# A change to a kernel

A Trainium2 kernel in raw Bass. Each change is traced through the code before it is run; then its result is given, and at the end why.

## The inputs

From the reference program:

~~~python
D_MODEL = 1024
BATCH = 1
SEQ = 128
DEPTH = 2
DEC_BATCH = 1
DEC_SEQ = 512
PAST_LEN = 128
GRID_W = 64
HEAD_DIM = 64
ATTN_WIDTH = D_MODEL // 2
ATTN_HEADS = ATTN_WIDTH // HEAD_DIM
ATTN_KV_HEADS = ATTN_HEADS // 4
ATTN_GROUP = ATTN_HEADS // ATTN_KV_HEADS
KV_WIDTH = ATTN_KV_HEADS * HEAD_DIM
HG_WIDTH = D_MODEL // 4
HG_DK = 64
HG_DV = 64
HG_HEADS = HG_WIDTH // HG_DK
FT_WIDTH = D_MODEL // 4
FT_CH = 64
FT_GROUPS = FT_WIDTH // FT_CH
MIX_WIDTH = ATTN_WIDTH + HG_WIDTH + FT_WIDTH
IN_WIDTH = ATTN_WIDTH + 2 * KV_WIDTH + 5 * HG_WIDTH + FT_WIDTH
IN_SPLITS = (
    ATTN_WIDTH,
    ATTN_WIDTH + KV_WIDTH,
    ATTN_WIDTH + 2 * KV_WIDTH,
    ATTN_WIDTH + 2 * KV_WIDTH + HG_WIDTH,
    ATTN_WIDTH + 2 * KV_WIDTH + 2 * HG_WIDTH,
    ATTN_WIDTH + 2 * KV_WIDTH + 3 * HG_WIDTH,
    ATTN_WIDTH + 2 * KV_WIDTH + 4 * HG_WIDTH,
    ATTN_WIDTH + 2 * KV_WIDTH + 5 * HG_WIDTH,
)
N_GROUPS = 4
EXPERTS_PER_GROUP = 4
N_EXPERTS = N_GROUPS * EXPERTS_PER_GROUP
~~~

The reference program's inputs, by name, type and shape:

~~~text
x_prompt: float32 [1, 128, 1024]
x_sample: float32 [1, 512, 1024]
cache_k: float32 [1, 2, 128, 2, 64]
cache_v: float32 [1, 2, 128, 2, 64]
state_fwd: float32 [1, 2, 4, 64, 64]
state_bwd: float32 [1, 2, 4, 64, 64]
c: float32 [1, 1024]
c_ctx: float32 [1024]
w_ada: float32 [2, 1024, 6144]
b_ada: float32 [2, 6144]
norm1_w: float32 [2, 1024]
norm2_w: float32 [2, 1024]
w_in: float32 [2, 1024, 2304]
q_norm_w: float32 [2, 64]
k_norm_w: float32 [2, 64]
hg_lb: float32 [2, 2, 256]
hg_norm_w: float32 [2, 64]
w_ft: float32 [2, 4, 64, 64]
w_out: float32 [2, 1024, 1024]
w_gr: float32 [2, 1024, 4]
b_gr: float32 [2, 4]
w_er: float32 [2, 1024, 16]
b_er: float32 [2, 16]
w_gate: float32 [2, 16, 1024, 256]
w_up: float32 [2, 16, 1024, 256]
w_down: float32 [2, 16, 256, 1024]
~~~

## The kernel

This version passes the check below. Parts that the changes do not touch are left out, as marked.

~~~python
from contextlib import ExitStack
import concourse.bass as bass
from concourse import mybir
ALU = mybir.AluOpType
ACT = mybir.ActivationFunctionType
AX_X = mybir.AxisListType.X
F32 = mybir.dt.float32
F32R = mybir.dt.float32r
I32 = mybir.dt.int32
U8 = mybir.dt.uint8
P = 128
D = 1024
KC = D // P
DEPTH = 2
NP, NS = 128, 512
TOK = NP + NS
TT = TOK // P
GROUPS = ((0, 0, NP), (1, NP, TOK))
HD = 64
CH = 64
NCH = TOK // CH
PROMPT_CH = NP // CH
HALVES = (32, 16, 8, 4, 2, 1)
# ... lines 24 to 26 left out
MT = (TOPK * TOK + NE * (P - 1)) // P
# ... lines 28 to 34 left out
ADA_HALF, IN_ITEMS, OUT_ITEMS = 12, 9, 4
# ... lines 36 to 42 left out
def weight_stream():
# ... lines 44 to 64 stand in the diff
def samples(l, i):
# ... lines 66 to 73 stand in the diff
    c["ident"] = np.eye(P, dtype=np.float32)
# ... lines 75 to 77 left out
    c["blockones"] = bo
    c["ones"] = np.ones((P, P), np.float32)
    rot = np.zeros((P, P), np.float32)
# ... lines 81 to 94 left out
    half = 32
    inv = (1.0 / (np.float32(10000.0) ** (np.arange(0, half, 2, dtype=np.float32) / np.float32(half)))).astype(np.float32)
    t = np.arange(NS)
    row, col = (t // 64).astype(np.float32), (t % 64).astype(np.float32)
    cosT, sinT = np.zeros((P, NS), np.float32), np.zeros((P, NS), np.float32)
# ... lines 100 to 102 left out
        cosT[p], sinT[p] = np.cos(ang), np.sin(ang)
# ... lines 104 to 108 left out
        both = np.stack([np.cos(a) * s, np.sin(a) * s], 0)
        return both.reshape(2, n // P, P, n).transpose(2, 0, 1, 3).astype(np.float32).copy()
    c["dft_s"], c["dft_p"] = dft(NS), dft(NP)
    lvl = np.zeros((P, 2, len(HALVES), P), np.float32)
# ... lines 113 to 123 left out
    c["tileno"] = tn
# ... lines 125 to 146 left out
AFTER = {1: ("gate", 0), 2: ("gate", 1), 3: ("gate", 2), 4: ("gate", 3), 6: ("silu", 0), 7: ("silu", 1),
# ... lines 148 to 153 left out
def build_program(nc, A, C, outs):
    y_prompt, y_sample, o_ck, o_cv, o_sf, o_sb = outs
    ctx = ExitStack()
    with ctx:
        def sb(name, shape, dt=F32):
            return ctx.enter_context(nc.sbuf_tensor(name, shape, dt))
        def sem(name):
            return ctx.enter_context(nc.semaphore(name))
        K = {n: sb("c_" + n, list(C[n].shape), U8 if n == "lvl" else F32) for n in CONSTS}
        ident, blockones, ones, rot, tri = (K[n] for n in ("ident", "blockones", "ones", "rot", "tri"))
# ... lines 164 to 168 left out
        pT = sb("pT", [P, 15, TOK])
        pT_flat = pT[:, :, :].rearrange("p k t -> p (k t)")
        v_tok = sb("v_tok", [P, TT, P])
# ... lines 172 to 178 stand in the diff
        omlb = sb("omlb", [P, DEPTH, 4])
        eps_t = sb("eps_t", [P, 1])
        ckT = sb("ckT", [P, DEPTH, P])
        cv_tok = sb("cv_tok", [P, DEPTH, P])
        wr = sb("wr", [P, DEPTH, KC, NEG + NE])
        br = sb("br", [1, DEPTH, NEG + NE])
        wft = sb("wft", [P, DEPTH, 2, P])
# ... lines 186 to 192 stand in the diff
        scr = sb("scr", [P, 12, TOK])
        scr_flat = scr[:, :, :].rearrange("p k t -> p (k t)")
        st = sb("st", [P, 3, 8])
# ... lines 196 to 202 left out
        S = hT_flat[:, 0:9 * P].rearrange("p (n v) -> p n v", v=P)
        aT = hT_flat[:, 1280:2560].rearrange("p (n v) -> p n v", v=P)
        kk = hT_flat[:, 2560:2560 + 2 * TOK].rearrange("p (b t) -> p b t", b=2)
        lvl_f = pT_flat[:, 0:2 * len(HALVES) * P].rearrange("p (d i t) -> p d i t", d=2, t=P)
# ... lines 207 to 218 left out
        ps = ctx.enter_context(nc.psum_tensor("ps", [P, 8 * 512], F32))
        def bank(b, n=512, off=0):
            return ps[:, b * 512 + off:b * 512 + off + n]
# ... lines 222 to 228 stand in the diff
        xt_ps = sem("xt_ps"); xt_act = sem("xt_act"); xt_dve = sem("xt_dve")
        par_ps = sem("par_ps"); par_sb = sem("par_sb")
        cond_e = sem("cond_e"); cond_ok = sem("cond_ok"); lb_d = sem("lb_d"); lb_e = sem("lb_e")
        mods_ok = sem("mods_ok")
        nsq = sem("nsq"); nsum = sem("nsum"); nrs = sem("nrs"); nscaled = sem("nscaled"); h_ok = sem("h_ok")
        proj_ps = sem("proj_ps"); proj_act = sem("proj_act"); proj_dve = sem("proj_dve")
        qsq = sem("qsq"); qsum = sem("qsum"); qrs = sem("qrs"); qnorm = sem("qnorm")
        qrot = sem("qrot"); qcos = sem("qcos"); qk_ok = sem("qk_ok")
        ck_ps = sem("ck_ps"); ck_sb = sem("ck_sb"); cache_out = sem("cache_out"); ko_sb = sem("ko_sb"); rt_e = sem("rt_e")
        sc_ps = sem("sc_ps"); sc_max = sem("sc_max"); sc_exp = sem("sc_exp"); sc_inv = sem("sc_inv"); sc_norm = sem("sc_norm")
        pt_ps = sem("pt_ps"); pc_ps = sem("pc_ps"); pt_act = sem("pt_act"); pt_dve = sem("pt_dve"); pc_act = sem("pc_act"); av_ps = sem("av_ps"); av_sb = sem("av_sb")
        sl_e = sem("sl_e"); sl_ok = sem("sl_ok")
        gt_in = sem("gt_in"); gt_e = sem("gt_e"); gt_den = sem("gt_den"); gt_ln = sem("gt_ln"); gt_ok = sem("gt_ok")
        dk_d = sem("dk_d"); dk_e = sem("dk_e"); dk_ok = sem("dk_ok")
        lv_d = sem("lv_d"); lv_e = sem("lv_e"); lv_ok = sem("lv_ok")
        g_ps = sem("g_ps"); lone_ps = sem("lone_ps"); dg_in = sem("dg_in"); g_used = sem("g_used"); s_ok = sem("s_ok")
        inter_ps = sem("inter_ps"); intra_ps = sem("intra_ps")
        on_sq = sem("on_sq"); on_sum = sem("on_sum"); on_rs = sem("on_rs"); on_ok = sem("on_ok")
        state_out = sem("state_out")
        f_ab = sem("f_ab"); f_abs = sem("f_abs"); f_z = sem("f_z"); f_zs = sem("f_zs"); f_o = sem("f_o"); f_os = sem("f_os")
        op_ps = sem("op_ps"); x_mid = sem("x_mid")
        lgt_ps = sem("lgt_ps"); lgt_sb = sem("lgt_sb"); lg_ps = sem("lg_ps"); lg_sb = sem("lg_sb"); rt_m = sem("rt_m"); rk_ps = sem("rk_ps"); rt_ok = sem("rt_ok")
        hr_ps = sem("hr_ps"); hr_sb = sem("hr_sb"); hr_out = [sem(f"hr_out{i}") for i in range(2)]
        tb_in = sem("tb_in"); tb_ps = sem("tb_ps"); tb_ok = sem("tb_ok")
        xg_in = [sem(f"xg_in{i}") for i in range(XB)]; xg_ps = sem("xg_ps"); xk_act = sem("xk_act"); xk_dve = sem("xk_dve")
        w_used = sem("w_used"); gu_s = sem("gu_s"); hid_ok = sem("hid_ok")
        dn_sb = sem("dn_sb"); y_out = [sem(f"y_out{i}") for i in range(2)]
# ... lines 256 to 262 stand in the diff
        landed, slot_total = [], [0] * RING
# ... lines 264 to 266 left out
        def free_slot(eng, n):
            kind, l, i = STREAM[n]
            if kind == "ada":
                eng.wait_ge(ada_ps, l * 2 * ADA_HALF + i + 1)
# ... lines 271 to 274 left out
            else:
                eng.wait_ge(w_used, EXPERT_NTH[kind, l, i])
        def multiplied(eng, kind, l, i):
            eng.wait_ge(w_used, EXPERT_NTH[kind, l, i])
# ... lines 279 to 285 left out
                eng.wait_ge(x_new, KC * TT * l)
# ... lines 287 to 297 stand in the diff
                return slot(n), slot_in[n % RING]
            experts = [None, None]
            for n, (kind, l, i) in enumerate(STREAM):
                dst, s = next_item(n)
                cols = dst.rearrange("p (k n) -> p k n", k=KC)
                if kind == "ada":
                    sp.dma_start(cols, A["w_ada"][l].rearrange("(k p) n -> p k n", p=P)[:, :, 256 * i:256 * i + 256]).then_inc(s, 16)
                elif kind == "in":
                    w_in = A["w_in"][l].rearrange("(k p) n -> p k n", p=P)
                    c0 = IN_ORDER[i]
                    if c0 < 2:
                        view = dst.rearrange("p (k c b j) -> p k c b j", k=KC, c=2, b=2)
                        for b in range(2):
                            for c in range(2):
                                at = 256 * b + 128 * c0 + 64 * c
                                sp.dma_start(view[:, :, c, b, :], w_in[:, :, at:at + 64]).then_inc(s, 16)
# ... lines 314 to 323 left out
                else:
                    if kind == "gate":
                        if i == 0:
                            sp.wait_ge(rt_ok, l + 1)
                        experts[i % 2] = sp.value_load(tile_e[0:1, i:i + 1], min_val=0, max_val=NE - 1)
                    name = {"gate": "w_gate", "up": "w_up", "down": "w_down"}[kind]
                    w = A[name][l, bass.ds(experts[i % 2], 1)]
                    if kind == "down":
# ... lines 332 to 337 stand in the diff
            all_of(sp, y_out, DEPTH - 1, MT, 16)
            sp.wait_ge(fin_out, 16 * TT)
# ... lines 340 to 342 left out
            def seq(ins):
                steps[0] += 1
                ins.then_inc(pool_step, 1)
                pool.wait_ge(pool_step, steps[0])
# ... lines 347 to 367 left out
                    nc.gpsimd.tensor_tensor(scr[:, 2 + i % 2, 0:NS], pT[:, c, NP:], K["cosT"][:], ALU.mult).then_inc(qcos, 1)
# ... lines 369 to 428 left out
        def _(act):
            steps = [0]
            def seq(ins):
                steps[0] += 1
                ins.then_inc(act_step, 1)
                act.wait_ge(act_step, steps[0])
            def A_(out, in_, f, **kw):
                return nc.scalar.activation(out, in_, f, **kw)
# ... lines 437 to 457 left out
            A_(csc[:, 0, :], par[:, PA_COND:PA_COND + 16], ACT.Exp, scale=-1.0).then_inc(cond_e, 1)
            act.wait_ge(lb_d, 1)
            A_(lbt[:, 1, :], lbt[:, 0, :], ACT.Exp).then_inc(lb_e, 1)
            A_(lbt[:, 3, :], lbt[:, 2, :], ACT.Exp).then_inc(lb_e, 1)
            for t in range(TT):
# ... lines 463 to 469 stand in the diff
                        act.wait_ge(nsum, n0 + k - 1)
                    if which == 0:
                        x_whole(act, l)
                    else:
                        act.wait_ge(x_mid, l * 2 * KC + 2 * (k + 1))
                    A_(scr[:, k % 2, :], xT[:, k, :], ACT.Square).then_inc(nsq, 1)
                act.wait_ge(nsum, n0 + KC)
                rs = scr[:, 2, :]
# ... lines 478 to 495 stand in the diff
                n = 4 * l + i
                act.wait_ge(gt_in, 2 * (n + 1))
                for j in range(2):
                    A_(scr[:, 2 + j, :], scr[:, 4 + j, :], ACT.Exp).then_inc(gt_e, 1)
                act.wait_ge(gt_den, n + 1)
                A_(scr[:, 6, :], scr[:, 7, :], ACT.Ln).then_inc(gt_ln, 1)
                if l > 0:
                    A_(scr[:, 8, :], scr[:, 9, :], ACT.Ln).then_inc(gt_ln, 1)
            def silu(l, i):
# ... lines 505 to 508 left out
                A_(scr[:, i % 2, :], pT[:, GATE_CHUNKS[i], :], ACT.Exp, scale=-1.0).then_inc(sl_e, 1)
            def qk(l, i):
# ... lines 511 to 516 left out
                evacuated(l, 8 if c == 4 else 10 + c)
                act.wait_ge(sl_ok, 4 * (l + 1))
                A_(r, pT[:, c, :], ACT.Square).then_inc(qsq, 1)
                act.wait_ge(qsum, n + 1)
# ... lines 521 to 532 stand in the diff
                        dst, src = PROJ_EVAC[u](pT, v_tok, i_tok, ps)
                        A_(dst, src, ACT.Copy).then_inc(proj_act, 1)
                    if u in AFTER:
                        kind, i = AFTER[u]
                        {"gate": gate, "silu": silu, "qk": qk}[kind](l, i)
# ... lines 538 to 543 left out
                A_(kout, bank(5, P), ACT.Copy).then_inc(ko_sb, 1)
                act.wait_ge(ko_sb, l + 1)
                act.dma_start(o_ck[0, l].rearrange("t h d -> t (h d)"), kout).then_inc(cache_out, 16)
                for i in range(NPAIR + 2):
# ... lines 548 to 558 left out
                    if i >= 2:
# ... lines 560 to 566 left out
                        if j % TT != 0:
                            act.wait_ge(pc_ps, samples(l, j))
                            t0 = TBUF[j % 2][0]
                            A_(scr[:, t0:t0 + 2, NS:], bank(6, 2 * P).rearrange("p (b q) -> p b q", b=2), ACT.Copy).then_inc(pc_act, 1)
                for p in range(2):
                    for d in range(2):
# ... lines 573 to 577 left out
                        A_(scr[:, 8, :], pT[:, C_HF + 2 * d + p, :], ACT.Exp).then_inc(dk_e, 1)
                        act.wait_ge(dk_d, u + 1)
                        A_(scr[:, 10, :], scr[:, 10, :], ACT.Exp).then_inc(dk_e, 1)
                        for i in range(6):
# ... lines 582 to 587 stand in the diff
                            act.dma_start((o_sf, o_sb)[d][0, l, 2 * p + h], S[hs, 1, hs]).then_inc(state_out, 16)
# ... lines 589 to 591 left out
                    A_(r, ps[:, 3072:3072 + TOK], ACT.Square).then_inc(on_sq, 1)
                    act.wait_ge(on_sum, n + 1)
                    seq(A_(r, ps[:, 0:TOK], ACT.Ln, scale=1.0 / HD, bias=eps_t[:, 0:1]))
                    A_(r, r, ACT.Exp, scale=-0.5).then_inc(on_rs, 1)
                for p in range(2):
                    n = 2 * l + p
# ... lines 598 to 604 stand in the diff
                    n = l * TT + t
# ... lines 606 to 608 left out
                    A_(hrow[:, t % 2, :].rearrange("t (k p) -> t k p", k=KC),
                       ps[:, 1024 * (t % 2):1024 * (t % 2) + D].rearrange("t (p k) -> t k p", k=KC), ACT.Copy).then_inc(hr_sb, 1)
# ... lines 611 to 622 stand in the diff
                    if i >= 2:
                        multiplied(act, "up", l, i - 2)
                    A_(xk[:, i % 2, 0:4, :], bank(0).rearrange("p (k s) -> p k s", k=4), ACT.Copy).then_inc(xk_act, 1)
                all_of(act, hr_out, l, TT, 16)
                half_x(0)
                for i in range(MT):
# ... lines 629 to 633 left out
                    A_(sg[:, j, :], bank(2 + j, DE), ACT.Silu).then_inc(gu_s, 1)
                    if i + 1 < MT:
                        half_x(i + 1)
                    if i >= 2:
                        act.wait_ge(dn_sb, n - 1)
                        act.dma_start(y_dram[(i - 2) * P:(i - 1) * P, :], yb[:, i % 2, :]).then_inc(y_out[i % 2], 16)
                act.wait_ge(dn_sb, MT * (l + 1) - 1)
                act.dma_start(y_dram[(MT - 2) * P:(MT - 1) * P, :], yb[:, MT % 2, :]).then_inc(y_out[MT % 2], 16)
                j = (MT - 1) % 2
                act.wait_ge(dn_sb, MT * (l + 1))
                act.dma_start(y_dram[(MT - 1) * P:MT * P, :], yb[:, j, :]).then_inc(y_out[j], 16)
                def weigh(t):
                    act.wait_ge(y_in[t % 2], 32 * nth(l, TT, t))
                    A_(y1[:, t % 2, :], y1[:, t % 2, :], ACT.Copy, scale=wgt[:, t, 0:1]).then_inc(y_w, 1)
                def output(t):
                    act.wait_ge(fin_ps, t + 1)
                    A_(xrow[:, t, :], ps[:, 2048 + 1024 * (t % 2):2048 + 1024 * (t % 2) + D], ACT.Copy).then_inc(fin_sb, 1)
                    act.wait_ge(fin_sb, t + 1)
# ... lines 652 to 664 stand in the diff
                        if t + 1 < TT:
                            weigh(t + 1)
                        output(t)
        @block.vector
        def _(dve):
            steps = [0]
            V = nc.vector
            def seq(ins):
                steps[0] += 1
                ins.then_inc(dve_step, 1)
                dve.wait_ge(dve_step, steps[0])
            dve.wait_ge(par_ps, 3)
            V.tensor_copy(ckT[:], bank(5, 2 * P).rearrange("p (l t) -> p l t", l=2)).then_inc(ck_sb, 1)
            seq(V.tensor_copy(par[:, PB0:PB0 + 96], bank(4, 96, PB0)))
            seq(V.tensor_copy(par[:, 0:PA_ROWS], bank(4, PA_ROWS)))
            V.tensor_scalar(par[:, PA_QN:PA_QN + DEPTH], par[:, PA_QN:PA_QN + DEPTH], HD ** -0.5, None, ALU.mult).then_inc(par_sb, 1)
            dve.wait_ge(cond_e, 1)
# ... lines 682 to 689 stand in the diff
            V.tensor_tensor(lbt[:, 2, :], l1, lb[:, 0, :], ALU.subtract).then_inc(lb_d, 1)
            dve.wait_ge(lb_e, 2)
            seq(V.tensor_tensor(lbt[:, 0, :], lbt[:, 1, :], lbt[:, 3, :], ALU.add))
# ... lines 693 to 695 left out
            seq(V.tensor_scalar(omlb[:], lb[:], -1.0, 1.0, ALU.mult, ALU.add))
            for t in range(TT):
# ... lines 698 to 705 stand in the diff
                rs = scr[:, 2, :]
                for k in range(KC):
                    for g, a, b in GROUPS:
                        r = rs[:, NS:] if g == 0 else rs[:, 0:NS]
                        V.scalar_tensor_tensor(hT[:, k, a:b], xT[:, k, a:b], amul[:, l, which, k, g:g + 1], r,
                                               ALU.mult, ALU.mult).then_inc(nscaled, 1)
            def modulations(l, half):
                dve.wait_ge(ada_tr, (2 * l + half + 1) * ADA_HALF)
# ... lines 714 to 720 stand in the diff
                dve.wait_ge(mods_ok, 2 * l + half + 1)
            def evacuated(l, u):
# ... lines 723 to 752 left out
                V.tensor_tensor_scan(out=z[:, way], data0=K["restart"][:], data1=tn[:, way], initial=0.0,
                                     op0=ALU.mult, op1=ALU.add).then_inc(gt_ok, 1)
                dve.wait_ge(gt_ok, n + 1)
            def qk(l, i):
# ... lines 757 to 762 left out
                if i >= 1:
# ... lines 764 to 767 left out
                    seq(V.tensor_tensor(scr[:, 4, 0:NS], bank(4 + (i - 1) % 2), K["sinT"][:], ALU.mult))
                    dve.wait_ge(qcos, n + 1)
                    V.tensor_tensor(pT[:, c, NP:], scr[:, 4, 0:NS], scr[:, 2 + (i - 1) % 2, 0:NS], ALU.add).then_inc(qk_ok, 1)
            modulations(0, 0)
            for l in range(DEPTH):
# ... lines 773 to 779 stand in the diff
                        dst, src = PROJ_EVAC[u](pT, v_tok, i_tok, ps)
                        V.tensor_copy(dst, src).then_inc(proj_dve, 1)
                    if u in AFTER:
                        kind, i = AFTER[u]
# ... lines 784 to 813 left out
                def decay_keys(p, d):
                    u = (l * 2 + p) * 2 + d
                    end = CH - 1 if d == 0 else 0
# ... lines 817 to 822 left out
                for p in range(2):
                    for d in range(2):
# ... lines 825 to 827 left out
                        end = CH - 1 if d == 0 else 0
# ... lines 829 to 897 left out
                    dve.wait_ge(on_rs, n + 1)
                    seq(V.scalar_tensor_tensor(scr[:, 1, :], ps[:, 3072:3072 + TOK], par[:, PA_HN + l:PA_HN + l + 1],
                                               scr[:, 0, :], ALU.mult, ALU.mult))
                    V.tensor_tensor(pT[:, C_HG + p, :], pT[:, C_HG + p, :], scr[:, 1, :], ALU.mult).then_inc(on_ok, 1)
                dve.wait_ge(f_ab, l + 1)
                V.tensor_copy(scr_flat[:, 0:512], bank(6)).then_inc(f_abs, 1)
                for p in range(2):
# ... lines 905 to 910 stand in the diff
                    for g, a, b in GROUPS:
                        V.scalar_tensor_tensor(xT[:, c, a:b], ps[:, 1024 * (c % 3) + a:1024 * (c % 3) + b],
                                               mods[:, l, 2, c, g:g + 1], xT[:, c, a:b], ALU.mult, ALU.add).then_inc(x_mid, 1)
# ... lines 914 to 917 left out
                R = lambda at, n: rt[:, at:at + n]
# ... lines 919 to 928 left out
                iota4 = K["tileno"][:, 32:36].unsqueeze(1).to_broadcast([P, TT, 4])
# ... lines 930 to 981 left out
                                    K["tileno"][:, 0:MT].unsqueeze(2).to_broadcast([P, MT, 16]), ALU.is_le))
# ... lines 983 to 995 left out
                sl, q, tile, row = R(380, 10), R(400, 10), R(410, 10), R(420, 10)
# ... lines 997 to 999 left out
                seq(V.tensor_tensor(at_or_below, K["tileno"][:, 0:MT].unsqueeze(1).to_broadcast([P, 10, MT]),
                                    q.unsqueeze(2).to_broadcast([P, 10, MT]), ALU.is_le))
# ... lines 1002 to 1008 left out
                    ins = V.tensor_scalar(slot_tile[:, i, :], K["tileno"][:, 0:MT], tile[:, i:i + 1],
                                          K["tileno"][:, 40 + i % TT:41 + i % TT], ALU.is_equal, ALU.mult)
# ... lines 1011 to 1021 left out
                for i in range(MT + 1):
# ... lines 1023 to 1032 left out
                    if i >= 1:
# ... lines 1034 to 1037 left out
                        V.tensor_copy(yb[:, j, :], ps[:, 2048 + 1024 * j:2048 + 1024 * j + D]).then_inc(dn_sb, 1)
                for t in range(TT):
# ... lines 1040 to 1042 left out
                    V.scalar_tensor_tensor(y2[:, j, :], y2[:, j, :], wgt[:, t, 1:2], y1[:, j, :], ALU.mult, ALU.add).then_inc(y_sum, 1)
                    dve.wait_ge(yt_ps, n + 1)
                    g = 0 if t == 0 else 1
                    for k in range(KC):
                        V.scalar_tensor_tensor(xT[:, k, t * P:(t + 1) * P],
# ... lines 1048 to 1055 stand in the diff
            def item(n):
                pe.wait_ge(slot_in[n % RING], landed[n])
                return slot(n)
            def columns(out, lhs, rhs, parts, start, stop, **kw):
                for a, b in parts:
# ... lines 1061 to 1067 stand in the diff
            for l in range(DEPTH):
                last = nc.tensor.transpose(bank(5, P, P * l), ck_row[:, l, :], ident[:])
# ... lines 1070 to 1077 left out
            pe.wait_ge(cond_ok, 1)
            pe.wait_ge(ck_sb, 1)
            def norm(l, which):
                n0 = (l * 2 + which) * KC
                for k in range(KC):
                    pe.wait_ge(nsq, n0 + k + 1)
# ... lines 1084 to 1105 stand in the diff
                    pe.wait_ge(fin_sb, t - 1)
                if t == 0:
                    pe.wait_ge(dn_sb, MT * DEPTH)
                for k in range(KC):
# ... lines 1110 to 1124 stand in the diff
                    return ps[:, 1024 * (u % 2):1024 * (u % 2) + 1024]
# ... lines 1126 to 1131 stand in the diff
                        columns(ps[:, 3072:4096], blockones[:], scr[:, i % 2, :], WIDE, True, True).then_inc(qsum, 1)
                    if i >= 1:
# ... lines 1134 to 1137 left out
                        mm(bank(4 + (i - 1) % 2), rot[:], pT[:, c, NP:], start=True, stop=True).then_inc(qrot, 1)
# ... lines 1139 to 1164 left out
                for i in range(NPAIR + 3):
# ... lines 1166 to 1199 left out
                    if i >= 3:
# ... lines 1201 to 1210 left out
                        for s, v in enumerate(keys):
                            for b in range(2):
                                r = slice(64 * b, 64 * b + 64)
                                last = mm(bank(7, P)[r, :], v[:, r], scr[:, TBUF[j % 2][b], s * P:(s + 1) * P],
                                          start=(s == 0), stop=(s == len(keys) - 1))
# ... lines 1216 to 1221 stand in the diff
                        q, k = pT[:, C_HQ + p, :], decayed[:, 2 * d + p, :]
# ... lines 1223 to 1238 left out
                        for i in range(9):
                            t, h = order[i] // 2, slice(64 * (order[i] % 2), 64 * (order[i] % 2) + 64)
                            at = 1024 * (i % 2) + (i // 2) * P
# ... lines 1242 to 1247 stand in the diff
                            if i == 0:
# ... lines 1249 to 1252 left out
                            else:
# ... lines 1254 to 1261 left out
                                    scores(0, t)
# ... lines 1263 to 1268 stand in the diff
                                for j, ch in enumerate(order):
# ... lines 1270 to 1285 left out
                    pe.wait_ge(on_sq, n + 1)
# ... lines 1287 to 1292 stand in the diff
                last.then_inc(f_ab, 1)
# ... lines 1294 to 1332 left out
                for t in range(TT):
# ... lines 1334 to 1336 left out
                    for k in range(KC):
                        last = nc.tensor.transpose(ps[:, 1024 * (t % 2) + k * P:1024 * (t % 2) + (k + 1) * P],
                                                   hT[:, k, t * P:(t + 1) * P], ident[:])
# ... lines 1340 to 1346 stand in the diff
                for t in range(TT + 1):
                    out = bank(6, 16, 16 * t)
                    for s in range(t):
                        last = mm(out, ones[:], both[:, s, :], start=(s == 0), stop=(t == TT and s == TT - 1))
                    if t < TT:
# ... lines 1352 to 1364 stand in the diff
                def slots_in(i):
# ... lines 1366 to 1374 left out
                for i in range(MT + 1):
# ... lines 1376 to 1391 left out
                    if i >= 1:
# ... lines 1393 to 1396 left out
                        if i >= 3:
                            pe.wait_ge(dn_sb, n - 1)
                        for half in range(2):
                            for c in range(2):
# ... lines 1401 to 1409 stand in the diff
                    if t >= 2:
                        pe.wait_ge(x_new, 8 * (n - 1))
                    for k in range(KC):
# ... lines 1413 to 1421 stand in the diff
        "norm1_w", "norm2_w", "w_in", "q_norm_w", "k_norm_w", "hg_lb", "hg_norm_w", "w_ft", "w_out",
        "w_gr", "b_gr", "w_er", "b_er", "w_gate", "w_up", "w_down"]
_OUTS = [(1, NP, D), (1, NS, D), (1, DEPTH, NP, 2, HD), (1, DEPTH, NP, 2, HD), (1, DEPTH, 4, HD, HD), (1, DEPTH, 4, HD, HD)]
def kernel(**inputs):
# ... lines 1426 to 1430 left out
    arrays, A, C = {}, {}, {}
    for name in _INS:
        a = _np.ascontiguousarray(inputs[name])
        arrays[f"in_{name}_dram"] = a
        A[name] = nc.dram_tensor(f"in_{name}_dram", a.shape, _mybir.dt.from_np(a.dtype), kind="ExternalInput").ap()
    for name, a in shape_constants().items():
        arrays[f"const_{name}_dram"] = a
        C[name] = nc.dram_tensor(f"const_{name}_dram", a.shape, _mybir.dt.from_np(a.dtype), kind="ExternalInput").ap()
# ... lines 1439 to 1442 left out
~~~

## The check

Each version is built for the chip and then run in the instruction-level simulator with its race detector on. The run must end, and the outputs must be finite and agree with the reference within bounds. A version can fail by a data race, a semaphore race, a deadlock, NaN or inf, wrong values, a read of memory that it has not written, or a refusal by the build. The simulator fills memory that was never written with NaN and refuses most reads of bytes that still belong to an earlier tile.

## Change 1, to the kernel above

~~~diff
--- before.py
+++ after.py
@@ -44,21 +44,19 @@
     s = []
     for l in range(DEPTH):
         if l == 0:
-            s += [("ada", l, i) for i in range(2 * ADA_HALF)]
+            s += [("ada", l, i) for i in range(ADA_HALF)]
         s += [("in", l, i) for i in range(IN_ITEMS)]
+        s += [("ada", l, ADA_HALF + i) for i in range(ADA_HALF)]
         s += [("out", l, i) for i in range(OUT_ITEMS)]
         if l + 1 < DEPTH:
             s += [("ada", l + 1, i) for i in range(ADA_HALF)]
         s += expert_items(l)
-        if l + 1 < DEPTH:
-            s += [("ada", l + 1, ADA_HALF + i) for i in range(ADA_HALF)]
     return s
 STREAM = weight_stream()
 ITEM = {item: n for n, item in enumerate(STREAM)}
 XB = 4
 EXPERT_ITEMS = [item for l in range(DEPTH) for item in expert_items(l)]
 EXPERT_NTH = {item: n + 1 for n, item in enumerate(EXPERT_ITEMS)}
-ADA_AT = (5, 7, 9, 10, 11, ADA_HALF)
 PA_COND, PA_N1, PA_N2, PA_QN, PA_KN, PA_HN, PA_LB, PA_ROWS = 0, 16, 32, 48, 50, 52, 54, 62
 PB0 = 64
 NPAIR = 4 * TT
@@ -66,8 +64,9 @@
     return l * 4 * (TT - 1) + i // TT * (TT - 1) + i % TT
 N_PARAM_DMAS = 12
 HEAD_TILE = {(h, t): 4 * h + t if t < 4 else 8 + h for h in range(2) for t in range(TT)}
-CONSTS = ("ident", "blockones", "ones", "rot", "tri", "dft64", "cosT", "sinT",
-          "dft_s", "dft_p", "lvl", "restart", "tileno")
+CONSTS = ("ident", "ones", "restart", "lvl", "blockones", "rot", "cosT", "sinT", "tri", "dft64", "tileno",
+          "dft_s", "dft_p")
+FIRST_CONSTS, MID_CONSTS, LATE_CONSTS = CONSTS[0:2], CONSTS[2:11], CONSTS[11:]
 def shape_constants():
     import numpy as np
     c = {}
@@ -172,7 +171,8 @@
         i_tok = sb("i_tok", [P, TT, 256])
         ring = sb("ring", [P, RING, 2048])
         par = sb("par", [P, 160])
-        cond = sb("cond", [P, 2, KC])
+        cond = sb("cond", [P, 2 * KC + 30])
+        sel = sb("sel", [64, 2])
         csc = sb("csc", [P, 2, 16])
         lbt = sb("lbt", [P, 4, 4])
         lb = sb("lb", [P, DEPTH, 4])
@@ -186,7 +186,7 @@
         s_init = sb("s_init", [P, DEPTH, 2, 2, P])
         decayed_at = nc.sbuf_base
         decayed = sb("decayed", [P, 4, TOK])
-        mrow = sb("mrow", [2, 2, 256])
+        mrow = sb("mrow", [64, 2, 256])
         mods = sb("mods", [P, DEPTH, 6, KC, 2])
         amul = sb("amul", [P, DEPTH, 2, KC, 2])
         scr_at = nc.sbuf_base
@@ -222,7 +222,7 @@
         h_dram = nc.dram_tensor("h_rows", (TOK, D), F32).ap()
         y_dram = nc.dram_tensor("y_rows", (SLOTS, D), F32).ap()
         consts_in = sem("consts_in"); params_in = sem("params_in"); x_in = sem("x_in")
-        late_in = sem("late_in")
+        late_in = sem("late_in"); dft_in = sem("dft_in"); lvl_ok = sem("lvl_ok")
         slot_in = [sem(f"slot_in{i}") for i in range(RING)]
         ada_ps = sem("ada_ps"); ada_sb = sem("ada_sb"); ada_tr = sem("ada_tr")
         zero_done = sem("zero_done")
@@ -256,7 +256,13 @@
         y_in = [sem(f"y_in{i}") for i in range(2)]; y_w = sem("y_w"); y_sum = sem("y_sum"); yt_ps = sem("yt_ps"); x_new = sem("x_new")
         fin_ps = sem("fin_ps"); fin_sb = sem("fin_sb"); fin_out = sem("fin_out")
         dve_step = sem("dve_step"); act_step = sem("act_step"); pool_step = sem("pool_step")
-        N_CONST = len(CONSTS) - 1
+        N_CONST = len(MID_CONSTS)
+        def ada_row(i):
+            return bank(2 + i % 2, 256)
+        def ada_row_next(i):
+            return bank(4 + i % 2, 256)
+        ada_row_heads = bank(7, 256, P)
+        HEADS_MODS = 3 * P
         def item_dmas(n):
             kind, l, i = STREAM[n]
             return 4 if kind == "in" and IN_ORDER[i] < 2 else 3 if kind == "out" else 1
@@ -287,11 +293,10 @@
         block = ctx.enter_context(nc.Block())
         @block.sync
         def _(sp):
-            sp.dma_start(K["ident"][:], C["ident"]).then_inc(x_in, 16)
+            for n in FIRST_CONSTS:
+                sp.dma_start(K[n][:], C[n]).then_inc(x_in, 16)
             sp.dma_start(xrow[:, 0, :], A["x_prompt"][0]).then_inc(x_in, 16)
             sp.dma_start(xrow[:, 1:TT, :], A["x_sample"][0].rearrange("(t p) d -> p t d", p=P)).then_inc(x_in, 16)
-            for n in CONSTS[1:]:
-                sp.dma_start(lvl_f if n == "lvl" else K[n][:], C[n]).then_inc(consts_in, 16)
             def next_item(n):
                 if n >= RING:
                     free_slot(sp, n - RING)
@@ -332,6 +337,12 @@
                         sp.dma_start(dst.rearrange("p (k n) -> p k n", k=2), w.rearrange("e (k p) n -> p (e k) n", p=P)).then_inc(s, 16)
                     else:
                         sp.dma_start(dst, w.rearrange("e (p k) n -> p (e k n)", p=P)).then_inc(s, 16)
+                if (kind, l, i) == ("in", 0, 1):
+                    for c in MID_CONSTS:
+                        sp.dma_start(lvl_f if c == "lvl" else K[c][:], C[c]).then_inc(consts_in, 16)
+                if (kind, l, i) == ("in", 0, 4):
+                    for c in LATE_CONSTS:
+                        sp.dma_start(K[c][:], C[c]).then_inc(dft_in, 16)
             sp.wait_ge(cache_out, 16 * 2 * DEPTH)
             sp.wait_ge(state_out, 16 * 8 * DEPTH)
             all_of(sp, hr_out, DEPTH - 1, TT, 16)
@@ -463,7 +474,7 @@
                 if t % 2 == 0:
                     act.wait_ge(xt_ps, t + 1)
                     A_(xT[:, :, t * P:(t + 1) * P], ps[:, 0:1024].rearrange("p (k t) -> p k t", k=KC), ACT.Copy).then_inc(xt_act, 1)
-            def norm(l, which):
+            def root(l, which):
                 n0 = (l * 2 + which) * KC
                 for k in range(KC):
                     if n0 + k >= 2:
@@ -478,18 +489,19 @@
                 seq(A_(rs[:, 0:NS], bank(5), ACT.Ln, scale=1.0 / D, bias=eps_t[:, 0:1]))
                 seq(A_(rs[:, NS:], bank(6, NP), ACT.Ln, scale=1.0 / D, bias=eps_t[:, 0:1]))
                 A_(rs, rs, ACT.Exp, scale=-0.5).then_inc(nrs, 1)
+            def shift(l, which):
+                n0 = (l * 2 + which) * KC
                 for k in range(KC):
                     act.wait_ge(nscaled, 2 * (n0 + k + 1))
                     for g, a, b in GROUPS:
                         A_(hT[:, k, a:b], hT[:, k, a:b], ACT.Identity,
                            bias=mods[:, l, 3 * which, k, g:g + 1]).then_inc(h_ok, 1)
-            def ada(l, half, first=0, end=ADA_HALF):
-                for i in range(first, end):
-                    n = (2 * l + half) * ADA_HALF + i
-                    act.wait_ge(ada_ps, n + 1)
-                    if n >= 2:
-                        act.wait_ge(ada_tr, n - 1)
-                    A_(mrow[:, i % 2, :], bank(4 + i % 2, 256)[0:2, :], ACT.Copy).then_inc(ada_sb, 1)
+            def ada(l, half, i, row):
+                n = (2 * l + half) * ADA_HALF + i
+                act.wait_ge(ada_ps, n + 1)
+                if n >= 2:
+                    act.wait_ge(ada_tr, n - 1)
+                A_(mrow[:, i % 2, :], row[0:64, :], ACT.Copy).then_inc(ada_sb, 1)
             def evacuated(l, u):
                 act.wait_ge(proj_act if u % 2 == 0 else proj_dve, 9 * l + u // 2 + 1)
             def gate(l, i):
@@ -521,12 +533,15 @@
                 seq(A_(r, ps[:, 3072:3072 + TOK], ACT.Ln, scale=1.0 / HD, bias=eps_t[:, 0:1]))
                 A_(r, r, ACT.Exp, scale=-0.5).then_inc(qrs, 1)
             act.wait_ge(zero_done, 3)
-            ada(0, 0)
             for l in range(DEPTH):
+                root(l, 0)
+                if l == 0:
+                    for i in range(ADA_HALF):
+                        ada(0, 0, i, ada_row(i))
                 act.wait_ge(mods_ok, 2 * l + 1)
-                norm(l, 0)
+                shift(l, 0)
                 if l == 0:
-                    ada(0, 1)
+                    act.wait_ge(lvl_ok, 1)
                 for u in range(18):
                     if u % 2 == 0:
                         act.wait_ge(proj_ps, 18 * l + u + 1)
@@ -582,6 +597,10 @@
                             n = u * 6 + i
                             act.wait_ge(lv_d, 2 * (n + 1))
                             A_(scr[:, 2 + i % 2, :], scr[:, 2 + i % 2, :], ACT.Exp).then_inc(lv_e, 1)
+                            if d == 0 and i >= 1:
+                                ada(l, 1, 6 * p + i - 1, ada_row_heads)
+                        if d == 0:
+                            ada(l, 1, 6 * p + 5, ada_row_heads)
                         act.wait_ge(s_ok, 8 * (u + 1))
                         for h in range(2):
                             hs = slice(64 * h, 64 * h + 64)
@@ -598,7 +617,8 @@
                     act.wait_ge(f_o, n + 1)
                     A_(pT[:, C_FT + p, NP:], bank(6), ACT.Copy).then_inc(f_os, 1)
                     A_(pT[:, C_FT + p, 0:NP], bank(7, NP), ACT.Copy).then_inc(f_os, 1)
-                norm(l, 1)
+                root(l, 1)
+                shift(l, 1)
                 act.wait_ge(lgt_ps, l + 1)
                 A_(lgt, ps[0:NEG + NE, 0:TOK], ACT.Copy).then_inc(lgt_sb, 1)
                 for t in range(TT):
@@ -611,12 +631,14 @@
                     act.wait_ge(hr_sb, n + 1)
                     act.dma_start(h_dram[t * P:(t + 1) * P, :], hrow[:, t % 2, :]).then_inc(hr_out[t % 2], 16)
                 if l + 1 < DEPTH:
-                    ada(l + 1, 0, 0, 5)
+                    for i in range(5):
+                        ada(l + 1, 0, i, ada_row_next(i))
                 act.wait_ge(rt_m, 2 * l + 1)
                 A_(rt[:, 130:150], rt[:, 130:150], ACT.Exp).then_inc(rt_e, 1)
                 A_(rt[:, 360:365], rt[:, 360:365], ACT.Exp).then_inc(rt_e, 1)
                 if l + 1 < DEPTH:
-                    ada(l + 1, 0, 5)
+                    for i in range(5, ADA_HALF):
+                        ada(l + 1, 0, i, ada_row_next(i))
                 def half_x(i):
                     n = l * MT + i
                     act.wait_ge(xg_ps, n + 1)
@@ -652,13 +674,8 @@
                     dst = y_prompt[0] if t == 0 else y_sample[0, (t - 1) * P:t * P, :]
                     act.dma_start(dst, xrow[:, t, :]).then_inc(fin_out, 16)
                 if l + 1 < DEPTH:
-                    ada(l + 1, 1, 0, ADA_AT[0])
-                    weigh(0)
-                    weigh(1)
                     for t in range(TT):
-                        ada(l + 1, 1, ADA_AT[t], ADA_AT[t + 1])
-                        if t + 2 < TT:
-                            weigh(t + 2)
+                        weigh(t)
                 else:
                     weigh(0)
                     for t in range(TT):
@@ -682,8 +699,10 @@
             dve.wait_ge(par_sb, 1)
             seq(V.tensor_scalar(csc[:, 0, :], csc[:, 0, :], 1.0, None, ALU.add))
             seq(V.reciprocal(csc[:, 1, :], csc[:, 0, :]))
-            V.tensor_tensor(cond[:].rearrange("p g k -> p (g k)"), par[:, PA_COND:PA_COND + 16], csc[:, 1, :],
-                            ALU.mult).then_inc(cond_ok, 1)
+            seq(V.memset(cond[:], 0.0))
+            V.tensor_tensor(sel[:], ident[0:64, 0:2], ident[0:64, 32:34], ALU.add)
+            V.tensor_tensor(cond[:, 0:2 * KC].rearrange("p (k g) -> p k g", g=2), par[:, PA_COND:PA_COND + 16].rearrange("p (g k) -> p k g", g=2),
+                            csc[:, 1, :].rearrange("p (g k) -> p k g", g=2), ALU.mult).then_inc(cond_ok, 1)
             l0, l1 = par[:, PA_LB:PA_LB + 4], par[:, PA_LB + 4:PA_LB + 8]
             seq(V.tensor_tensor(lb[:, 0, :], l0, l1, ALU.max))
             seq(V.tensor_tensor(lbt[:, 0, :], l0, lb[:, 0, :], ALU.subtract))
@@ -698,8 +717,6 @@
                 if t % 2 == 1:
                     dve.wait_ge(xt_ps, t + 1)
                     V.tensor_copy(xT[:, :, t * P:(t + 1) * P], ps[:, 1024:2048].rearrange("p (k t) -> p k t", k=KC)).then_inc(xt_dve, 1)
-            dve.wait_ge(consts_in, 16 * N_CONST)
-            seq(V.tensor_copy(K["lvl"][:], lvl_f))
             def norm(l, which):
                 n0 = (l * 2 + which) * KC
                 dve.wait_ge(nrs, 2 * l + which + 1)
@@ -714,7 +731,7 @@
                 at = PB0 + 48 * l + 24 * half
                 bias = par[:, at:at + 24].unsqueeze(2).to_broadcast([P, 24, 2])
                 seq(V.tensor_tensor(mods[:, l, 3 * half:3 * half + 3].rearrange("p s k g -> p (s k) g"),
-                                    bank(7, 48).rearrange("p (n g) -> p n g", g=2), bias, ALU.add))
+                                    bank(7, 48, HEADS_MODS * half).rearrange("p (n g) -> p n g", g=2), bias, ALU.add))
                 at = (PA_N1, PA_N2)[half] + 8 * l
                 w = par[:, at:at + 8].unsqueeze(2).to_broadcast([P, KC, 2])
                 V.scalar_tensor_tensor(amul[:, l, half], mods[:, l, 3 * half + 1], 1.0, w, ALU.add, ALU.mult).then_inc(mods_ok, 1)
@@ -773,7 +790,8 @@
                 x_whole(dve, l)
                 norm(l, 0)
                 if l == 0:
-                    modulations(0, 1)
+                    dve.wait_ge(consts_in, 16 * N_CONST)
+                    V.tensor_copy(K["lvl"][:], lvl_f).then_inc(lvl_ok, 1)
                 for u in range(18):
                     if u % 2 == 1:
                         dve.wait_ge(proj_ps, 18 * l + u + 1)
@@ -905,6 +923,7 @@
                     n = 2 * l + p
                     dve.wait_ge(f_z, n + 1)
                     V.tensor_copy(scr_flat[:, 1280 * (1 + p):1280 * (2 + p)], ps[:, 1536 * p:1536 * p + 1280]).then_inc(f_zs, 1)
+                modulations(l, 1)
                 for c in range(KC):
                     n = l * KC + c
                     dve.wait_ge(op_ps, n + 1)
@@ -1048,8 +1067,6 @@
                                                ps[:, 1024 * j + k * P:1024 * j + (k + 1) * P],
                                                mods[:, l, 5, k, g:g + 1], xT[:, k, t * P:(t + 1) * P],
                                                ALU.mult, ALU.add).then_inc(x_new, 1)
-                if l + 1 < DEPTH:
-                    modulations(l + 1, 1)
         @block.tensor
         def _(pe):
             mm = nc.tensor.matmul
@@ -1061,7 +1078,7 @@
                     ins = mm(out[:, a:b], lhs, rhs[:, a:b], start=start, stop=stop, **kw)
                 return ins
             WIDE = ((0, 512), (512, TOK))
-            pe.wait_ge(x_in, 48)
+            pe.wait_ge(x_in, 64)
             pe.wait_ge(params_in, 16 * (N_PARAM_DMAS + 4))
             nc.tensor.transpose(bank(4, PA_ROWS), rows[0:PA_ROWS, 0, :], ident[0:PA_ROWS, 0:PA_ROWS]).then_inc(par_ps, 1)
             nc.tensor.transpose(bank(4, 96, PB0), rows[0:96, 1, :], ident[0:96, 0:96]).then_inc(par_ps, 1)
@@ -1084,22 +1101,26 @@
                     sq = scr[:, k % 2, :]
                     mm(bank(5), ones[:], sq[:, NP:], start=(k == 0), stop=(k == KC - 1))
                     mm(bank(6, NP), ones[:], sq[:, 0:NP], start=(k == 0), stop=(k == KC - 1)).then_inc(nsum, 1)
-            def ada(l, half, first, end):
+            def ada_product(l, half, i, row, evacuated):
+                w = item(ITEM["ada", l, ADA_HALF * half + i]).rearrange("p (k n) -> p k n", k=KC)
+                if evacuated > 0:
+                    pe.wait_ge(ada_sb, evacuated)
+                for k in range(KC):
+                    r = slice(32 * (k % 2), 32 * (k % 2) + 32)
+                    last = mm(row[r, :], cond[:, 2 * k:2 * k + 32], w[:, k, :], start=(k < 2), stop=(k >= KC - 2))
+                last.then_inc(ada_ps, 1)
+            def ada_columns(l, half, i):
+                pe.wait_ge(ada_sb, (2 * l + half) * ADA_HALF + i + 1)
+                for j in range(2):
+                    last = mm(bank(7, 2, HEADS_MODS * half + 4 * i + 2 * j), mrow[:, i % 2, j * P:(j + 1) * P], sel[:],
+                              start=True, stop=True)
+                last.then_inc(ada_tr, 1)
+            def ada(l, row, first, end):
                 for i in range(first, end + (end == ADA_HALF)):
-                    n = (2 * l + half) * ADA_HALF + i
                     if i < ADA_HALF:
-                        w = item(ITEM["ada", l, ADA_HALF * half + i]).rearrange("p (k n) -> p k n", k=KC)
-                        if n >= 2:
-                            pe.wait_ge(ada_sb, n - 1)
-                        for k in range(KC):
-                            last = mm(bank(4 + i % 2, 256)[0:2, :], cond[:, :, k], w[:, k, :], start=(k == 0), stop=(k == KC - 1))
-                        last.then_inc(ada_ps, 1)
+                        ada_product(l, 0, i, row(i), 2 * l * ADA_HALF + i - 1)
                     if i >= 1:
-                        pe.wait_ge(ada_sb, n)
-                        for j in range(2):
-                            last = nc.tensor.transpose(bank(7, 2, 4 * (i - 1) + 2 * j), mrow[:, (i - 1) % 2, j * P:(j + 1) * P],
-                                                       ident[0:2, 0:2])
-                        last.then_inc(ada_tr, 1)
+                        ada_columns(l, 0, i - 1)
             def output(t):
                 pe.wait_ge(x_new, KC * (TT * (DEPTH - 1) + t + 1))
                 if t >= 2:
@@ -1110,15 +1131,10 @@
                     last = nc.tensor.transpose(ps[:, 2048 + 1024 * (t % 2) + k * P:2048 + 1024 * (t % 2) + (k + 1) * P],
                                                xT[:, k, t * P:(t + 1) * P], ident[:])
                 last.then_inc(fin_ps, 1)
-            ada(0, 0, 0, ADA_HALF)
-            pe.wait_ge(consts_in, 16 * N_CONST)
-            pe.wait_ge(late_in, 16 * 16 * DEPTH)
             for l in range(DEPTH):
                 norm(l, 0)
                 if l == 0:
-                    pe.wait_ge(mods_ok, 1)
-                    pe.wait_ge(nrs, 1)
-                    ada(0, 1, 0, ADA_HALF)
+                    ada(0, ada_row, 0, ADA_HALF)
                 def unit(u):
                     if u >= 2:
                         pe.wait_ge(proj_act if u % 2 == 0 else proj_dve, 9 * l + (u - 2) // 2 + 1)
@@ -1126,6 +1142,8 @@
                 def qk(i):
                     if i < 5:
                         n = l * 5 + i
+                        if n == 0:
+                            pe.wait_ge(consts_in, 16 * N_CONST)
                         pe.wait_ge(qsq, n + 1)
                         if i >= 1:
                             pe.wait_ge(qrs, n)
@@ -1216,6 +1234,7 @@
                         last.then_inc(av_ps, 1)
                 pe.wait_ge(av_sb, NPAIR * (l + 1))
                 pe.wait_ge(sl_ok, 4 * (l + 1))
+                pe.wait_ge(late_in, 16 * 16 * DEPTH)
                 for p in range(2):
                     for d in range(2):
                         u = (l * 2 + p) * 2 + d
@@ -1242,6 +1261,10 @@
                             last = mm(out[:, at:at + P], scr[h, 11, t * P:(t + 1) * P],
                                       i_tok[h, t, p * P:(p + 1) * P], start=True, stop=True)
                         last.then_inc(g_ps, 1)
+                        def row_product(a):
+                            ada_product(l, 1, 6 * p + a, ada_row_heads, (2 * l + 1) * ADA_HALF + 6 * p + a)
+                        if d == 0:
+                            row_product(0)
                         for i in range(7):
                             g = g0 + 2 + i
                             out = buffer(g)
@@ -1263,6 +1286,10 @@
                                 pe.wait_ge(lone_ps, u * 6 + i)
                                 last = scores(1, 4)
                             last.then_inc(g_ps, 1)
+                            if d == 0 and i <= 5:
+                                ada_columns(l, 1, 6 * p + i)
+                                if i < 5:
+                                    row_product(i + 1)
                             if i == 5:
                                 pe.wait_ge(s_ok, 8 * (u + 1))
                                 pe.wait_ge(dk_ok, 2 * u + 2)
@@ -1287,6 +1314,7 @@
                     pe.wait_ge(g_used, (u + 1) * 9)
                     columns(ps[:, 0:1024], blockones[:], scr[:, 0, :], WIDE, True, True).then_inc(on_sum, 1)
                 pe.wait_ge(on_ok, 2 * (l + 1))
+                pe.wait_ge(dft_in, 16 * len(LATE_CONSTS))
                 for p in range(2):
                     for s in range(2):
                         last = mm(bank(6, P, (2 * p + s) * P), K["dft64"][:, s, :], wft[:, l, p, :], start=True, stop=True)
@@ -1340,7 +1368,7 @@
                     last.then_inc(hr_ps, 1)
                 if l + 1 < DEPTH:
                     pe.wait_ge(lg_sb, l + 1)
-                    ada(l + 1, 0, 0, 5)
+                    ada(l + 1, ada_row_next, 0, 5)
                 pe.wait_ge(rt_m, 2 * (l + 1))
                 pe.wait_ge(nrs, 2 * l + 2)
                 both = rt[:, 560:640].rearrange("p (t e) -> p t e", t=TT)
@@ -1352,13 +1380,13 @@
                         mm(out, tri[:], both[:, t, :], start=(t == 0), stop=True)
                 last.then_inc(rk_ps, 1)
                 if l + 1 < DEPTH:
-                    ada(l + 1, 0, 5, 8)
+                    ada(l + 1, ada_row_next, 5, 8)
                 pe.wait_ge(tb_in, l + 1)
                 for i in range(TOPK * TT):
                     last = mm(bank(6, MT, P), slot_row[:, i, :], slot_tile[:, i, :], start=(i == 0), stop=(i == TOPK * TT - 1))
                 last.then_inc(tb_ps, 1)
                 if l + 1 < DEPTH:
-                    ada(l + 1, 0, 8, ADA_HALF)
+                    ada(l + 1, ada_row_next, 8, ADA_HALF)
                     pe.wait_ge(mods_ok, 2 * l + 3)
                 pe.wait_ge(hr_sb, TT * (l + 1))
                 pe.wait_ge(rt_ok, l + 1)
@@ -1401,9 +1429,6 @@
                                 last = mm(bank(4 + 2 * j + half), hid[:, j, c, :], w[:, c, 512 * half:512 * half + 512],
                                           start=(c == 0), stop=(c == 1))
                         last.then_inc(w_used, 1)
-                if l + 1 < DEPTH:
-                    pe.wait_ge(dn_sb, MT * (l + 1))
-                    ada(l + 1, 1, 0, ADA_AT[0])
                 for t in range(TT):
                     n = l * TT + t
                     pe.wait_ge(y_sum, n + 1)
@@ -1413,9 +1438,7 @@
                         last = nc.tensor.transpose(ps[:, 1024 * (t % 2) + k * P:1024 * (t % 2) + (k + 1) * P],
                                                    y2[:, t % 2, k * P:(k + 1) * P], ident[:])
                     last.then_inc(yt_ps, 1)
-                    if l + 1 < DEPTH:
-                        ada(l + 1, 1, ADA_AT[t], ADA_AT[t + 1])
-                    elif t >= 1:
+                    if l + 1 == DEPTH and t >= 1:
                         output(t - 1)
             output(TT - 1)
 _INS = ["x_prompt", "x_sample", "cache_k", "cache_v", "state_fwd", "state_bwd", "c", "c_ctx", "w_ada", "b_ada",
~~~

### Trace

1. Hunks in order.
 - `weight_stream`: `ada(l, 12..23)` now sits between `in` and `out` of the same layer. `ADA_AT` goes.
 - `CONSTS` is reordered: FIRST = ident, ones; MID = nine arrays; LATE = dft_s, dft_p.
 - `cond` becomes [P, 46], `sel` [64, 2] is new, `mrow` has 64 rows.
 - New semaphores `dft_in` and `lvl_ok`. New rows: banks 2/3, banks 4/5, and bank 7 columns 128..383. `HEADS_MODS` = 384.
 - SP queue: constants are issued at three points.
 - ACT: `norm` splits into `root` and `shift`; `ada` moves into the startup, the heads and the routing.
 - DVE: `sel`, the new `cond` layout, `lvl` copied after the first norm, and `modulations(l, 1)` after the FT copies.
 - PE: `ada_product` and `ada_columns` replace the old loop; the waits on `x_in`, `consts_in`, `late_in` and `dft_in` change or move.

2. Is the new product right? `cond` column 2k+g holds group g of chunk k. `cond[:, 2*k:2*k+32]` for k=7 spans 14..45, inside 46. Output rows 0 and 1 of each quadrant are the wanted ones; rows 2..31 are other finite products, since the memset zeroes the tail. Even k go to partitions 0..31, odd k to 32..63. `start=(k < 2)` opens each quadrant once, and `has_written` is cleared per bank and quadrant, so k=1 does not disturb k=0. `stop=(k >= KC - 2)` covers k=6 and k=7.

3. The sum: `sel` is ident[0:64, 0:2] + ident[0:64, 32:34], with ones at (0,0), (32,0), (1,1), (33,1). `mrow[:, i % 2, j*P:(j+1)*P]` transposed times `sel` gives [128, 2] with both halves added. All 64 rows of `mrow` are written by `row[0:64, :]`. Contraction is 64, starting at partition 0 on both operands. Legal.

4. Is `sel` visible to PE? Its writer carries no increment, but the next Vector instruction carries `cond_ok`. ScalarE and VectorE queues are strict FIFO by the Trainium skill's "PSUM — Partial Sum Buffer". The `memset` is held by `seq`. The `ident` inputs both start at partition 0, and DVE passed `par_ps`, which follows PE's `x_in` wait.

5. Counts. FIRST gives 2 and xrow gives 2 DMAs: 64, matching `x_in, 64`. MID is CONSTS[2:11], nine arrays, `N_CONST` = 9. LATE is two. `restart`, `blockones`, `rot`, `cosT` are MID: DVE waits `consts_in` before u=0; PE waits at qk n=0. The gpsimd read of `cosT` follows qk work, which is downstream of both.

6. `lvl_f` aliases pT columns 0..1535. ACT's first compute write to pT is after `lvl_ok`; DVE's writes to those columns follow its own copy, behind waits on ACT work that followed `lvl_ok`. Later readers of `K["lvl"]` are downstream of ACT work that followed `lvl_ok`. No early pT writer is visible.

7. Ring order against use. PE consumes ada(0,0..11), in, ada(0,12..23) in the heads, out, ada(1,0..11), experts. The stream has the same order, and the `ada_ps` numbering n=(2l+half)*12+i rises in it. MID is issued after stream item 13, which at most needs earlier items freed; those are ada items (or `in` items PE can use without `consts_in` until qk). No cycle shows.

8. Startup counts: `ada_product(0,0,i)` waits `ada_sb >= i-1`; i=2 waits 1 before reusing bank 2. At l=1, i=0 waits 23, met by the heads. ACT for n waits `ada_tr >= n-1`, so `mrow` slot n-2 is consumed. Banks 2/3 held xT transposes, and ACT's squares come after `x_whole`, whose l=0 lines are left out. PE reaches `ada` after those squares.

9. Heads, p=0, d=0: `row_product(0)` waits (2l+1)*12, all earlier rows evacuated. `ada_columns(0)` waits one more; ACT supplies it after level 1's Exp. Can level 1's Exp need PE's later work? PE has issued everything up to index 0; `lv_d` for level 1 is made by lines left out. At index i ACT must reach level i+1 while PE has issued levels up to i-1, a lead of two on double-buffered scr[2+i%2]. Whether DVE waits for level i's scores before that is not printed. Open, a possible hang. For i=5 ACT evacuates after its loop, so no further level is needed.

10. Bank 7 in the heads. The output accumulator is ps[:, 3072:3712], so bank 7 columns 0..127. Rows occupy 128..383, columns 384..431: disjoint bytes. Could a `start` clear an open group's bits? Row work exists only for d=0 at indices up to 5, and `ada_columns(5)` precedes the printed `if i == 5` block with the order loop; d=1, which adds on, has none. If accumulation starts there, no group is open.

11. At p=1, could PE write bank 7 while DVE still reads the p=0 output for normalisation? `row_product(0)` comes after the nine state products, whose operand scr 11 comes from hidden steps. ACT's `dk_e` for u=2 follows its p=0 norm. DVE's order between `decay_keys(1, 0)` and its norm is left out. The bytes are disjoint; a bank conflict is possible but not shown.

12. `modulations(l, 1)` reads bank 7 columns 384..431 after `f_zs`. PE writes `bank(7, NP)` for f_o, with no wait on `mods_ok`. Data survives, because `start` clears bits only. On time, the read is 48 columns right after DVE's last copy, while the FT output probably fills bank 6 first. A same-bank overlap would be a collision by the skill's PSUM page, so this is the thinnest ordering printed. Later full use of bank 7 by `down` follows `mods_ok >= 2l+3`, a later DVE increment.

13. `late_in` moved behind attention. It counts 32 DMAs; `s_init`, `wft`, `wr`, `br` account for that many plausibly. PE's uses come later. A DVE or gpsimd read of `s_init` before the first `g_ps` would lose its transitive cover; those lines are left out.

14. Consumers of half 1: `mods[..., 2]` belongs to half 0, `mods[..., 3]` and `mods[..., 5]` are read after `modulations(l, 1)` by `shift(l, 1)` and x_new. Removed `weigh` interleaving leaves a plain loop with `y_in[t % 2]` waits. The SBUF tensors' sizes grow by 128 bytes a partition, before alignment.

15. Weighing: no certain fault is printed. The arithmetic, counts and ring order close. Riskiest is bank 7 sharing: the row reuse is closed by `pe.wait_ge(ada_sb, evacuated)`, while step 12 rests on timing and disjoint columns. Second is the hidden level lead of step 9, then the moved `late_in`. The forecast is a pass, with a bank race as the main alternative.

Verdict before the run: it passes the check (chance of passing: 62 in 100).

### Result

The version failed with a data race.

~~~text
PsumBankConflict: PSUM bank conflict (core 0): DVE READ(ps) and the earlier PE WRITE(ps) both use PSUM bank 7, partitions 0-31, and nothing orders them: the earlier instruction is PE instruction #1464 and engine DVE is only synchronized with PE instructions through #1454.
Prior Instruction I-8119 :  PE Matmult out=[dt.float32@ps_set+3584:[[4096, 128], [1, 128]]] in=[dt.float32@c_dft_p_set+128:[[256, 128], [1, 128]], dt.float32@scr_set+1408:[[7680, 128], [1, 128]]] start_tensor_calc=False stop_tensor_calc=True tile_size=(128, 128) tile_position=(0, 0)  update:S[f_o]++1
Current Instruction I-4462 : DVE TensorTensor wait:S[ada_tr]>=24 out=[dt.float32@mods_set+48:[[192, 128], [1, 48]]] in=[dt.float32@ps_set+3968:[[4096, 128], [1, 48]], dt.float32@par_set+88:[[160, 128], [1, 24], [0, 2]]] op=AluOpType.add  update:S[dve_step]++1
~~~

## Trying a fix

Step 12 found this. PE #1464 (I-8119, `f_o`) writes bank 7; DVE I-4462 reads `mods` columns from it after `ada_tr>=24`, synchronized only through #1454. Waiting for four `f_os` a layer orders DVE after PE's writes and ACT's bank 7 copies.

~~~diff
--- before.py
+++ after.py
@@ -924,4 +924,5 @@
                     dve.wait_ge(f_z, n + 1)
                     V.tensor_copy(scr_flat[:, 1280 * (1 + p):1280 * (2 + p)], ps[:, 1536 * p:1536 * p + 1280]).then_inc(f_zs, 1)
+                dve.wait_ge(f_os, 4 * (l + 1))
                 modulations(l, 1)
                 for c in range(KC):
~~~

ACT makes two `f_os` increments per `p`, so four a layer, each behind `f_o`. DVE has already given both `f_zs`, so no cycle shows. The next printed writers of bank 7 follow `x_mid`, and the out products stay in banks 0 to 5. The remaining risk is a later fault that this early stop hid, most likely in layer 1 or in left-out lines. Chance of passing: 77 in 100.

The patched version passed the check.

The run confirms that the `f_os` wait orders the read of `mods` columns after both layers' bank 7 outputs and ACT's copies of them. It is not confirmed on a chip, where the patched version was not run. The patch cures the fault. It gives up the overlap of `modulations(l, 1)` with the FT output.

## Why change 1 failed

The rule is in the Trainium skill's "PSUM — Partial Sum Buffer": two engines may not use one bank and quadrant at the same time, disjoint columns included. Before the change DVE read half 1 ahead of the projections or at the end of the layer before, so its later increments, such as `proj_dve`, stood between that read and the FT output. On a chip an overlap raises `PSUM_COLLISION` and mostly returns wrong data to the reader, here modulation values.

The trace in hindsight. Step 12 found the pair and saw that no wait on `mods_ok` held PE back. It then leaned on time: "the FT output probably fills bank 6 first". Likely timing orders nothing, and step 12 itself cited the collision rule. The verdict should have been a failure.

The timing guess also ignored the loop. `f_zs` is incremented once per p, so the p=0 output may start during DVE's 1280-column copy for p=1, before the read. ACT's `A_(pT[:, C_FT + p, 0:NP], bank(7, NP), ACT.Copy)` shows a bank 7 output for each p. PE's own waits there are left out, but the message shows that none of them orders that output after the read.

Step 12 also said that later full use of bank 7 follows `mods_ok >= 2l+3`. That wait stands under `if l + 1 < DEPTH`, so it exists only at l=0. At l=1 the cover must come from later DVE increments such as `x_mid`.

The doubts of steps 9, 11 and 13 concern lines that the patched version keeps, and its run reported nothing there. That settles nothing about the chip.

To carry over. When a change moves an engine's read or write of a shared PSUM bank, look for a semaphore path between that access and every other engine's nearest accesses to the same bank and quadrant, before and after it. Disjoint columns or likely timing must not close the question, least of all when a per-iteration increment releases the other engine early.
